# A change to a kernel

A Trainium2 kernel in raw Bass for eight cores. Each change is traced through the code before it is run; then its result is given, and at the end why.

## The inputs

From the reference program:

~~~python
D_MODEL = 1024
BATCH = 1
SEQ = 1024
DEPTH = 1
CTX_LEN = 256
GRID_W = 64
POOL_WIDTH = D_MODEL
POOL_GROUPS = 4
POOL_GROUP_DIM = POOL_WIDTH // POOL_GROUPS
POOL_WINDOWS = (2, 4, 8, 16)
N_HEADS = 16
QK_NOPE = 128
QK_ROPE = 64
V_DIM = 128
Q_LORA = 256
KV_LORA = 128
MLA_WIDTH = N_HEADS * V_DIM
ROPE_THETA = 10000.0
Q_BLOCK = 128
NORM_EPS = 1e-6
IN_SPLITS = (POOL_WIDTH, POOL_WIDTH, Q_LORA, KV_LORA + QK_ROPE, MLA_WIDTH, D_MODEL, D_MODEL)
IN_WIDTH = sum(IN_SPLITS)
kernel_name = "hybrid_pool_mla_prefix_dit_block"
_drawn_inputs = setup_inputs
def setup_inputs(seed: int = 0) -> dict:
    key = jax.random.key(seed)
    ks = jax.random.split(key, 20)
    f32 = jnp.float32
    n = lambda k, shape, s: jax.random.normal(k, shape, f32) * s
    return {
        "x": n(ks[0], (BATCH, SEQ, D_MODEL), 1.0),
        "c": n(ks[1], (BATCH, D_MODEL), 1.0),
        "ctx": n(ks[2], (BATCH, CTX_LEN, D_MODEL), 1.0),
        "c_ctx": n(ks[3], (D_MODEL,), 1.0),
        "ada_w": n(ks[4], (DEPTH, D_MODEL, 3 * D_MODEL), D_MODEL ** -0.5),
        "ada_b": n(ks[5], (DEPTH, 3 * D_MODEL), 0.02),
        "norm_g": 1.0 + n(ks[6], (DEPTH, D_MODEL), 0.05),
        "w_in": n(ks[7], (DEPTH, D_MODEL, IN_WIDTH), D_MODEL ** -0.5),
        "b_gate": n(ks[8], (DEPTH, 2 * D_MODEL), 0.02),
        "w_pool": n(ks[9], (DEPTH, POOL_GROUPS, POOL_GROUP_DIM, POOL_GROUP_DIM), POOL_GROUP_DIM ** -0.5),
        "pool_scale": 1.0 + n(ks[10], (DEPTH, POOL_WIDTH), 0.1),
        "q_norm_g": 1.0 + n(ks[11], (DEPTH, Q_LORA), 0.05),
        "w_qb": n(ks[12], (DEPTH, Q_LORA, N_HEADS * (QK_NOPE + QK_ROPE)), Q_LORA ** -0.5),
        "kv_norm_g": 1.0 + n(ks[13], (DEPTH, KV_LORA), 0.05),
        "w_kvb": n(ks[14], (DEPTH, KV_LORA, N_HEADS * (QK_NOPE + V_DIM)), KV_LORA ** -0.5),
        "w_proj_pool": n(ks[15], (DEPTH, POOL_WIDTH, D_MODEL), POOL_WIDTH ** -0.5),
        "w_proj_mla": n(ks[16], (DEPTH, MLA_WIDTH, D_MODEL), MLA_WIDTH ** -0.5),
        "w_out": n(ks[17], (DEPTH, D_MODEL, D_MODEL), D_MODEL ** -0.5),
        "final_g": 1.0 + n(ks[18], (D_MODEL,), 0.05),
    }
def setup_inputs(seed=0):
    import zlib
    import numpy as np
    out = dict(_drawn_inputs(seed))
    spreads = {}
    factors = {'ctx': 8.0,
     'ada_b': 4.093,
     'norm_g': 2.679,
     'b_gate': 8.0,
     'q_norm_g': 8.0,
     'kv_norm_g': 8.0}
    for name, (base, spread) in spreads.items():
        noise = np.random.default_rng([zlib.crc32(name.encode()), seed]).standard_normal(out[name].shape)
        drawn = base * np.exp(spread * noise) if base else spread * noise
        out[name] = __import__('jax').numpy.asarray(drawn.astype(out[name].dtype))
    for name, factor in factors.items():
        out[name] = (out[name] * factor).astype(out[name].dtype)
    return out
~~~

## The kernel

This version passes the check below. Parts that the changes do not touch are left out, as marked.

~~~python
from contextlib import ExitStack
import numpy as np
import concourse.bass as bass
from concourse import mybir
F32 = mybir.dt.float32
F32R = mybir.dt.float32r
BF16 = mybir.dt.bfloat16
ACT = mybir.ActivationFunctionType
ALU = mybir.AluOpType
AX_X = mybir.AxisListType.X
CORES = 8
P = 128
D = 1024
KT = D // P
# ... lines 15 to 18 left out
NKT = XT + CT
# ... lines 20 to 26 left out
ROPE = 64
RH = ROPE // 2
VD = 128
QL = 256
QLT = QL // P
KVL = 128
KVW = KVL + ROPE
# ... lines 34 to 36 left out
HALO = max(WINDOWS) // 2
LO_ROWS = 32
HALO_ROWS = 2 * LO_ROWS
QKT = KT // 4
# ... lines 41 to 45 left out
O_GM = O_KV + KVW
# ... lines 47 to 59 left out
STEP_UNITS = [[("gm", 0)], [("mix", 0), ("gp", 0)], [("gp", 1)], [("gm", 1)], [("pp", 0)], [("pp", 1)],
              [("mp", 0)], [("pm", 0), ("pm", 1)], [("gm", 2)], [("mp", 1)], [("gm", 3)], [("pm", 2)], [("pm", 3)],
              [], [("mm", 0)], [("pm", 4), ("gate", 0), ("pm", 5), ("gate", 1)]]
TAIL_UNITS = [("mm", 1), ("pm", 6), ("pm", 7), ("wo", 0)]
HALVED = ("mm", 0)
UNIT_PIECES = {"gm": 2, "gp": 2, "mp": 2, "mm": 2, "pp": 2, "pm": 1, "mix": 1, "wo": 4, "gate": 0}
RAW_KINDS = ("scale", "shift", "x", "qn", "qr", "kb", "mix", "gate")
# ... lines 67 to 74 stand in the diff
    for units in STEP_UNITS + [TAIL_UNITS]:
        for kind, n in units:
            pieces += [(kind, n * UNIT_PIECES[kind] + j) for j in range(UNIT_PIECES[kind])]
            if (kind, n) in GATE_AFTER:
                pieces.append(("gate", GATE_AFTER[kind, n]))
    return pieces
PIECES = stream_order()
# ... lines 82 to 88 stand in the diff
HALF_AT = {p: n for n, p in enumerate(HALVES)}
def unit_pieces(unit):
    kind, n = unit
    return [(kind, n * UNIT_PIECES[kind] + j) for j in range(UNIT_PIECES[kind])]
def step_pieces(h):
    units = STEP_UNITS[h] if h < HEADS else TAIL_UNITS if h == HEADS else []
    pieces = [p for u in units for p in unit_pieces(u) if p in SPLIT_AT]
# ... lines 96 to 100 left out
POOL_LOW = {("qa", 0), ("u", 0), ("u", 1), ("u", 2)}
# ... lines 102 to 113 left out
def w_uses():
    uses = [("kv", t) for t in range(NKT - 1)] + [("qa", 0), ("kv", NKT - 1)]
# ... lines 116 to 142 left out
T_USES += [("qn", n) for n in range(HEADS // 4)] + [("q2", n) for n in range(HEADS // 4)]
T_AT = {u: n for n, u in enumerate(T_USES)}
T_PT = len(T_USES)
T_ELSEWHERE = [T_AT["win", n] for n in (2, 3)]
PT_CHUNKS = ((0, 4), (4, 8), (8, NKT))
LATENT_CHUNKS = PT_CHUNKS
# ... lines 149 to 155 stand in the diff
ROW_AT = {r: n for n, r in enumerate(ROWS)}
TANH = [u for u in W_USES if u[0] in ("gm", "gp", "mp", "mm")]
TANH_AT = {u: n for n, u in enumerate(TANH)}
TURNED = [u for u in W_USES if u[0] in ("zT", "zpT", "yT")]
TURNED_AT = {u: n for n, u in enumerate(TURNED)}
TURNED_KINDS = ("zT", "zpT", "yT")
# ... lines 162 to 174 left out
def build_program(nc, k):
    with ExitStack() as ctx:
# ... lines 177 to 190 left out
        gain = sb("gain", [P, KT, 2])
        ssq = sb("ssq", [P, NKT + 1])
        rms = sb("rms", [P, NKT + 1])
        rstd = sb("rstd", [P, NKT + 1])
# ... lines 195 to 215 left out
        with ExitStack() as place:
            hT = sb("hT", [P, KT, P], place=place)
        row = sb("row", [P, 2, BANK])
        with ExitStack() as place:
            wc = sb("wc", [P, KT, 2, KVW], F32R, place)
# ... lines 221 to 231 left out
        with ExitStack() as place:
            wkv = sb("wkv", [P, KT, KVW], place=place)
            kv = sb("kv", [P, NKT, KVW], place=place)
# ... lines 235 to 239 left out
        with ExitStack() as place:
            xr = sb("xr", [P, D], place=place)
            xh = sb("xh", [P, D], place=place)
        hTH = sb("hTH", [P, KT, P], F32R)
        hTL = sb("hTL", [P, KT, P], F32R)
        with ExitStack() as early:
            with ExitStack() as place:
                wx = sb("wx", [P, KT, 2, KVW], F32R, place)
# ... lines 248 to 252 left out
            sb("wx_place", [P, 2 * KT * KVW], place=early)
            with ExitStack() as place:
                wg = sb("wg", [P, KT, KVW], place=place)
# ... lines 256 to 260 left out
            xhH = sb("xhH", [P, D], F32R, early)
            win = sb("win", [P, 2, GROUPS * P], F32R, early)
            with ExitStack() as place:
                kvb = sb("kvb", [P, 2, KVW], place=place)
            qr = sb("qr", [P, HEADS, ROPE], place=early)
            qnT = sb("qnT", [P, QLT, P], place=early)
            with ExitStack() as place:
                junk = sb("junk", [P, D], BF16, place)
                qn = sb("qn", [P, QL], place=place)
                kvrow = sb("kvrow", [P, KVW], place=place)
# ... lines 271 to 322 left out
        dve_step = sem("dve_step")
# ... lines 324 to 333 left out
        wg_rdy = sem("wg_rdy")
        wgH_rdy = sem("wgH_rdy")
        wgL_rdy = sem("wgL_rdy")
        ssq_rdy = sem("ssq_rdy")
        rms_rdy = sem("rms_rdy")
# ... lines 339 to 341 left out
        xhL_rdy = sem("xhL_rdy")
# ... lines 343 to 352 left out
        hTH_rdy = sem("hTH_rdy")
        hTL_rdy = sem("hTL_rdy")
# ... lines 355 to 403 left out
        def wait_used(eng, p):
            kind, j = p
            if kind in ("scale", "shift"):
                eng.wait_ge(rows_ps, j + 1 + 4 * (kind == "shift"))
            elif kind == "qn":
                eng.wait_ge(t_ps, T_AT["qn", 2 * j + 1] + 1)
# ... lines 410 to 415 left out
            else:
                last = {"qr": 1, "mix": 1}.get(kind, j if kind in ("u", "qa", "pm") else j // 2)
# ... lines 418 to 436 left out
        def t_freed(n):
            return n + 1 - sum(1 for u in T_USES[:n + 1] if u[0] == "qn")
# ... lines 439 to 443 left out
        def turned_rows(m):
            place = (psO[:], psW[0][:], psW[1][:], s_bank(2))[m] if m < 4 else psO[:]
            return place[:, 0:2 * QKT]
# ... lines 447 to 452 left out
        def low_part(engine, p, parts=1):
            engine.wait_ge(hi_rdy, SPLIT_AT[p] + 1)
            step = PW // parts
            for c in range(0, PW, step):
                cols = slice(c, c + step)
                last = engine.tensor_tensor(lo(p)[:, cols], raw(p)[:, cols], hi(p)[:, cols].bitcast(F32), ALU.subtract)
            return last
        def l_dve_count(u):
            return min(u + 1, L_KR) + max(0, u + 1 - L_Q)
        @block.sync
        def _(sp):
            def piece(p):
                i = AT[p]
                if i >= NR:
# ... lines 467 to 473 stand in the diff
                        sp.wait_ge(gate_used, 2 * (j + 1))
                    else:
                        wait_used(sp, old)
                source = k.xk[p[1]] if p[0] == "x" else k.stream[STREAM_AT[p]]
                sp.dma_start(raw(p), source).then_inc(raw_in[i % NR], 16)
            def row_of(r):
                n = ROW_AT[r]
                if n == 0:
                    sp.wait_ge(hTL_rdy, 1)
                if n >= 2:
                    sp.wait_ge(w_free, W_AT[ROWS[n - 2]] + 1)
                sp.dma_start(row[:, n % 2, :], k.rows[n:n + 1, :].to_broadcast([P, BANK])).then_inc(row_in[n % 2], 16)
            sp.dma_start(vt[:], k.vt).then_inc(vt_in, 16)
            for p in PIECES:
# ... lines 488 to 494 stand in the diff
                    sp.dma_start(cinv[:], k.cinv).then_inc(tab_in, 16)
                if p == ("gm", 2):
                    sp.wait_ge(l_ps, L_END)
                    sp.dma_start(wv[:], k.wv).then_inc(wv_in, 16)
                if p == ("mix", 0):
                    row_of(("mix", 0))
# ... lines 501 to 503 left out
                if p == ("gate", 3):
                    wait_used(sp, ("pp", 3))
                    sp.dma_start(gate[:], k.gate_b.to_broadcast([P, D])).then_inc(gate_in, 16)
                piece(p)
            sp.wait_ge(pv_ps, PAIRS)
            sp.dma_start(xo[:], k.xk[0][:, 0:D]).then_inc(end_in, 16)
            sp.dma_start(fg[:], k.final_g.to_broadcast([P, D])).then_inc(end_in, 16)
            for c, half_rdy in enumerate((out0_rdy, out1_rdy)):
                sp.wait_ge(half_rdy, 1)
                cc = slice(c * BANK, (c + 1) * BANK)
                sp.dma_start(k.out[:, cc], resg[:, cc]).then_inc(out_done, 16)
            sp.wait_ge(out_done, 32)
        @block.gpsimd
        def _(pool):
            def low(p):
                if p in SPLIT_AT and lo_on_pool(p):
                    low_part(nc.gpsimd, p, POOL_PARTS).then_inc(lo_pool, 1)
            nc.gpsimd.memset(ones[:], 1.0).then_inc(ones_rdy, 1)
# ... lines 522 to 527 stand in the diff
            low(("qa", 0))
            low(("u", 0))
            low(("u", 1))
            pool.wait_ge(ctokH_rdy, 1)
            for t in range(0, NKT, 2):
                last = nc.gpsimd.tensor_tensor(ctokL[:, t:t + 2, :], cn[:, t:t + 2, :],
                                               ctokH[:, t:t + 2, :].bitcast(F32), ALU.subtract)
# ... lines 535 to 537 left out
            nc.gpsimd.tensor_tensor(q2[:, 0:half, 1, :], qr[:, 0:half, :], q2[:, 0:half, 0, :].bitcast(F32),
                                    ALU.subtract).then_inc(q2L_rdy, 1)
# ... lines 540 to 544 left out
        def _(act):
            settle = Settled(act, act_step)
            def copy(out, x, scale=1.0):
                return nc.scalar.activation(out, x, ACT.Copy, scale=scale)
            def high(p):
# ... lines 550 to 553 left out
                copy(hi(p), raw(p)).then_inc(hi_rdy, 1)
            def ada_rows(m):
                act.wait_ge(rows_ps, m + 1)
                j = m % 4
                if m == 4:
                    act.wait_ge(ada_ps, 4)
                copy(ada_row[:, j * GD:(j + 1) * GD], s_bank(j % 2 if m < 4 else 2)[:, 0:GD]).then_inc(rows_rdy, 1)
            def turned_x(n):
                act.wait_ge(t_ps, n + 1)
                if n >= XB:
                    act.wait_ge(w_ps, (n - XB) // 2 + 1)
                copy(xTH[:, n % XB, :], psT[n % 2][:]).then_inc(t_hi, 1)
            def windowed(pair):
                for n in range(4 * pair, 4 * pair + 4):
# ... lines 568 to 573 left out
                    for kt in (n % 4 * 2, n % 4 * 2 + 1):
                        nc.scalar.activation(gtH[:, :, kt, :], window_sums(n, kt), ACT.Identity, scale=gain[:, kt, 0:1]
                                             ).then_inc(gtH_rdy, 1)
            def latents_out(u):
                act.wait_ge(l_ps, u + 1)
                t0, t1 = LATENT_CHUNKS[u]
                copy(cTH[:, t0 * P:t1 * P], s_bank(u % 3)[:, 0:(t1 - t0) * P]).then_inc(l_act, 1)
            act.wait_ge(vt_in, 16)
            nc.scalar.activation(th_c[:].rearrange("p a j -> p j a"),
                                 vt[:, V_C:V_C + 2 * KT].rearrange("p (j a) -> p j a", j=2), ACT.Tanh, scale=0.5
# ... lines 584 to 586 left out
            ada_rows(0)
            for j in range(4):
                if j < 3:
                    ada_rows(j + 1)
                else:
                    turned_x(0)
                    turned_x(1)
                act.wait_ge(wg_rdy, j + 1)
                q = slice(j * QKT, (j + 1) * QKT)
                copy(wx[:, q, 0, :], wg[:, q, :]).then_inc(wgH_rdy, 1)
            def square(t):
                rows = P
                if t < NKT:
                    wait_raw(act, ("x", t // 2))
                    src = x_tile(t)
                else:
# ... lines 603 to 611 stand in the diff
                act.wait_ge(ssq_rdy, done)
                rows = P if t0 < NKT else HALO_ROWS
                nc.scalar.activation(rms[0:rows, t0:t0 + n], ssq[0:rows, t0:t0 + n], ACT.Sqrt, scale=1.0 / D,
                                     bias=eps[0:rows, 0:1]).then_inc(rms_rdy, 1)
            turned_x(2)
# ... lines 617 to 645 stand in the diff
            high(("u", 0))
            act.wait_ge(kvb_ps, 1)
            copy(kvrow[0:2, :], psO[0:2, 0:KVW]).then_inc(kvrow_rdy, 1)
            act.wait_ge(w_ps, W_AT["qa", 0] + 1)
            settle(nc.scalar.activation(junk[:, 0:QL], bank(("qa", 0))[:, 0:QL], ACT.Square, accum_out=qss[:, 0:1]))
            nc.scalar.activation(qss[:, 1:2], qss[:, 0:1], ACT.Sqrt, scale=1.0 / QL, bias=eps[:, 0:1]
# ... lines 652 to 654 left out
            def query(n):
                act.wait_ge(t_ps, T_AT["qn", n] + 1)
                copy(qnope[:, 4 * n:4 * n + 4, :], psT[T_AT["qn", n] % 2][:].rearrange("p (a n) -> p a n", n=P)
# ... lines 658 to 663 left out
            nc.scalar.activation(lrms[:], lss[:], ACT.Sqrt, scale=1.0 / KVL, bias=eps[:, 0:1]).then_inc(lrms_rdy, 1)
            act.wait_ge(cn_rdy, 1)
            copy(ctokH[:], cn[:]).then_inc(ctokH_rdy, 1)
# ... lines 667 to 671 left out
            copy(krH[:], kr[:].unsqueeze(2).to_broadcast([P, NKT, 2, ROPE])).then_inc(krH_rdy, 1)
            high(("u", 2))
            for u in range(L_KR, L_Q):
                act.wait_ge(l_ps, u + 1)
                t0, b = 2 * (u - L_KR), s_bank(u % 3)
                copy(k2H[:, t0 * P:(t0 + 2) * P], b[:, 0:2 * P])
                copy(k2L[:, t0 * P:(t0 + 2) * P], b[:, 2 * P:4 * P]).then_inc(l_act, 1)
            for n in range(HEADS // 4):
                if n == 1:
                    act.wait_ge(qr_rdy, 2)
                    copy(q2[:, :, 0, :], qr[:]).then_inc(q2H_rdy, 1)
                u = L_Q + n
                act.wait_ge(l_ps, u + 1)
                nc.scalar.activation(qtH[:, 4 * n:4 * n + 4, :], s_bank(u % 3).rearrange("p (a n) -> p a n", a=4),
                                     ACT.Identity, scale=vt[:, V_KG:V_KG + 1]).then_inc(l_act, 1)
# ... lines 687 to 697 left out
            def turned_weights(h, c):
# ... lines 699 to 703 left out
                copy(ptH[:, t0:t1, (h % 2) * P:(h % 2 + 1) * P],
                     psT[(T_PT + n) % 2][:, 0:(t1 - t0) * P].rearrange("p (a n) -> p a n", n=P)).then_inc(t_hi, 1)
            def latent_out(pair):
# ... lines 707 to 709 left out
                nc.scalar.activation(olat[:], psO[:, 0:2 * P], ACT.Identity, scale=kgh[:, 0:1]).then_inc(olat_rdy, 1)
            def turned(use):
                act.wait_ge(w_ps, W_AT[use] + 1)
                copy(turned_tiles(use)[0], bank(use)[:].rearrange("p (a n) -> p a n", n=P)).then_inc(turnedH, 1)
            def tanh_of(use):
# ... lines 715 to 723 left out
                nc.scalar.activation(dst, src, ACT.Tanh, scale=0.5).then_inc(th_rdy, 1)
# ... lines 725 to 774 left out
            nc.scalar.activation(frms[:, 1:2], frms[:, 0:1], ACT.Sqrt, scale=1.0 / D, bias=eps[:, 0:1]
                                 ).then_inc(frms_rdy, 1)
            act.wait_ge(frms_rdy, 3)
            nc.scalar.activation(resg[:, BANK:D], resg[:, BANK:D], ACT.Identity, scale=frms[:, 2:3]
                                 ).then_inc(out1_rdy, 1)
        @block.vector
        def _(dve):
            settle = Settled(dve, dve_step)
            tt, stt, ts = nc.vector.tensor_tensor, nc.vector.scalar_tensor_tensor, nc.vector.tensor_scalar
            def sub_hi(out, x, h):
                return tt(out, x, h.bitcast(F32), ALU.subtract)
# ... lines 786 to 789 left out
            settle(nc.vector.memset(cond32[:], 0.0))
            dve.wait_ge(vt_in, 16)
            ts(qgs[:], vt[:, V_QG:V_QG + QLT], SCALE, None, ALU.mult)
            ts(kgh[:], vt[:, V_KG:V_KG + 1], 0.5, None, ALU.mult)
            dve.wait_ge(th_c_rdy, 1)
            stt(out=cond[:].rearrange("p a j -> p j a"), in0=th_c[:].rearrange("p a j -> p j a"), scalar=1.0,
                in1=vt[:, V_C:V_C + 2 * KT].rearrange("p (j a) -> p j a", j=2), op0=ALU.add, op1=ALU.mult
# ... lines 797 to 802 left out
            def turned_x(n):
                dve.wait_ge(t_hi, n + 1)
                sub_hi(xTL[:, n % XB, :], psT[n % 2][:], xTH[:, n % XB, :]).then_inc(t_free, 1)
            def modulation(m):
                dve.wait_ge(ada_ps, m + 1)
                q = slice(m % 4 * QKT, (m % 4 + 1) * QKT)
                bias = (V_SC if m < 4 else V_SH) + m % 4 * QKT
                out = (mod_scale if m < 4 else mod_shift)[:, q, :]
                parts = turned_rows(m).rearrange("p (a j) -> p a j", j=2)
                step = stt(out=out, in0=parts, scalar=0.5,
                           in1=vt[:, bias:bias + QKT].unsqueeze(2).to_broadcast([P, QKT, 2]), op0=ALU.mult,
# ... lines 814 to 817 left out
                settle(step)
                ng = V_NG + m * QKT
                stt(out=gain[:, q, :], in0=out, scalar=1.0,
                    in1=vt[:, ng:ng + QKT].unsqueeze(2).to_broadcast([P, QKT, 2]), op0=ALU.add, op1=ALU.mult
                    ).then_inc(scale_rdy, 1)
                dve.wait_ge(scale_rdy, m + 1)
# ... lines 824 to 837 stand in the diff
                    turned_x(1)
                modulation(j)
                gained_weights(j)
                gained_low(j)
            def latents_of(t):
                dve.wait_ge(w_ps, W_AT["kv", t] + 1)
                ps = bank(("kv", t))
                settle(ts(kv[:, t, :], ps[:, 0:KVW], rstd[:, t:t + 1], None, ALU.mult))
                stt(out=kv[:, t, :], in0=ps[:, KVW:2 * KVW], scalar=rstd[:, t:t + 1], in1=kv[:, t, :], op0=ALU.mult,
                    op1=ALU.add).then_inc(w_free, 1)
            def windowed(pair):
                for n in range(4 * pair, 4 * pair + 4):
                    dve.wait_ge(gtH_rdy, 2 * n + 2)
                    for kt in (n % 4 * 2, n % 4 * 2 + 1):
                        last = stt(out=gtL[:, :, kt, :], in0=window_sums(n, kt), scalar=gain[:, kt, 0:1],
                                   in1=gtH[:, :, kt, :].bitcast(F32), op0=ALU.mult, op1=ALU.subtract)
                    last.then_inc(win_free if pair else t_free, 1)
            def own_tokens(j):
                dve.wait_ge(shift_rdy, j + 1)
                for kt in range(j * QKT, (j + 1) * QKT):
                    last = ts(hT[:, kt, :], psS[:, kt * P:(kt + 1) * P], gain[:, kt, 0:1], mod_shift[:, kt, 0:1],
                              ALU.mult, ALU.add)
                if j == 3:
                    last.then_inc(hT_rdy, 1)
# ... lines 862 to 869 stand in the diff
            ts(xr[:], x_tile(0), rstd[:, 0:1], None, ALU.mult).then_inc(xr_rdy, 1)
# ... lines 871 to 910 stand in the diff
            dve.wait_ge(kvb_ps, 2)
            settle(nc.vector.tensor_copy(kvb[:].rearrange("p a n -> p (a n)"), s_bank(2)[:, 0:2 * KVW]))
            latents_of(NKT - 1)
            dve.wait_ge(w_ps, W_AT["qnT", 0] + 1)
            for i in range(QLT):
                last = ts(qnT[:, i, :], bank(("qnT", 0))[:, i * P:(i + 1) * P], qgs[:, i:i + 1], None, ALU.mult)
# ... lines 917 to 919 left out
            tt(kv[:, 0:XT, :], kv[:, 0:XT, :], kvb[:, 0:1, :].to_broadcast([P, XT, KVW]), ALU.add)
            tt(kv[:, XT:, :], kv[:, XT:, :], kvb[:, 1:2, :].to_broadcast([P, CT, KVW]), ALU.add).then_inc(kv_rdy, 1)
            def branch_in(g):
                dve.wait_ge(w_ps, W_AT["u", g] + 1)
                ts(pooled[:, g * GD:(g + 1) * GD], bank(("u", g))[:, 0:GD], cinv[:, g:g + 1], None, ALU.mult
# ... lines 925 to 929 left out
            settle(nc.vector.reciprocal(lrstd[:], lrms[:]))
            tt(cn[:], kv[:, :, 0:KVL], lrstd[:].unsqueeze(2).to_broadcast([P, NKT, KVL]), ALU.mult).then_inc(cn_rdy, 1)
            dve.wait_ge(tab_in, 32)
            branch_in(0)
            first, second = kv[:, 0:XT, KVL:KVL + RH], kv[:, 0:XT, KVL + RH:KVW]
            tt(rtmp[:, 0], first, kcs[:, 0], ALU.mult)
            tt(rtmp[:, 1], second, kcs[:, 1], ALU.mult)
            tt(rtmp[:, 2], second, kcs[:, 0], ALU.mult)
            settle(tt(rtmp[:, 3], first, kcs[:, 1], ALU.mult))
            tt(kr[:, 0:XT, 0:RH], rtmp[:, 0], rtmp[:, 1], ALU.subtract)
            tt(kr[:, 0:XT, RH:ROPE], rtmp[:, 2], rtmp[:, 3], ALU.add)
            nc.vector.tensor_copy(kr[:, XT:, :], kv[:, XT:, KVL:KVW]).then_inc(kr_rdy, 1)
            for u in range(L_KR):
                dve.wait_ge(l_act, u + 1)
                t0, t1 = LATENT_CHUNKS[u]
                sub_hi(cTL[:, t0 * P:t1 * P], s_bank(u % 3)[:, 0:(t1 - t0) * P], cTH[:, t0 * P:t1 * P]
# ... lines 946 to 948 left out
            tt(krL[:], kr[:].unsqueeze(2).to_broadcast([P, NKT, 2, ROPE]), krH[:].bitcast(F32), ALU.subtract
               ).then_inc(krL_rdy, 1)
            def rotate(c):
# ... lines 952 to 955 left out
                cos, sin = (kcs[:, i, 0:1, :].to_broadcast([P, 8, RH]) for i in range(2))
                tt(rtmp[:, 0], ps[:, :, 0], cos, ALU.mult)
                tt(rtmp[:, 1], ps[:, :, 1], sin, ALU.mult)
                tt(rtmp[:, 2], ps[:, :, 1], cos, ALU.mult)
                tt(rtmp[:, 3], ps[:, :, 0], sin, ALU.mult).then_inc(w_free, 1)
                dve.wait_ge(w_free, W_AT["qr", c] + 1)
                h8 = slice(8 * c, 8 * c + 8)
                tt(qr[:, h8, 0:RH], rtmp[:, 0], rtmp[:, 1], ALU.subtract)
                tt(qr[:, h8, RH:ROPE], rtmp[:, 2], rtmp[:, 3], ALU.add).then_inc(qr_rdy, 1)
# ... lines 965 to 967 left out
            def query_low(n):
                dve.wait_ge(l_act, L_Q + n + 1)
                stt(out=qtL[:, 4 * n:4 * n + 4, :], in0=s_bank((L_Q + n) % 3).rearrange("p (a n) -> p a n", a=4),
                    scalar=vt[:, V_KG:V_KG + 1], in1=qtH[:, 4 * n:4 * n + 4, :].bitcast(F32), op0=ALU.mult,
                    op1=ALU.subtract).then_inc(l_dve, 1)
# ... lines 973 to 979 left out
            sub_hi(q2[:, half:, 1, :], qr[:, half:, :], q2[:, half:, 0, :]).then_inc(q2L_rdy, 1)
# ... lines 981 to 998 left out
            def turned_weights(h, c):
# ... lines 1000 to 1002 left out
                cols = slice((h % 2) * P, (h % 2 + 1) * P)
                sub_hi(ptL[:, t0:t1, cols], psT[(T_PT + n) % 2][:, 0:(t1 - t0) * P].rearrange(
# ... lines 1005 to 1009 left out
            def evacuate(use):
                kind, n = use
                ps = bank(use)
                cc = slice(n % 2 * BANK, (n % 2 + 1) * BANK)
                if kind not in TURNED_KINDS:
                    dve.wait_ge(w_ps, W_AT[use] + 1)
                if kind == "o":
                    dve.wait_ge(e_rdy, 2 * n + 2)
                    settle(nc.vector.reciprocal(rinv[:, 2 * n:2 * n + 2], sums[:, 2 * n:2 * n + 2]))
                    for j in range(2):
                        h = 2 * n + j
                        s = slice(h % HG * P, (h % HG + 1) * P)
                        last = stt(out=z[:, s], in0=ps[:, j * P:(j + 1) * P], scalar=rinv[:, h:h + 1],
                                   in1=sg[:, h // HG % 2, s], op0=ALU.mult, op1=ALU.mult)
                    last.then_inc(w_free, 1)
                elif kind in TURNED_KINDS:
                    dve.wait_ge(turnedH, TURNED_AT[use] + 1)
                    H, L = turned_tiles(use)
                    sub_hi(L, ps[:].rearrange("p (a n) -> p a n", n=P), H).then_inc(w_free, 1)
# ... lines 1029 to 1031 left out
                elif kind == "mix":
                    r = wait_row(use)
                    tt(pooled[:, cc], ps[:], r, ALU.mult).then_inc(w_free, 1)
                elif kind == "gm":
                    dve.wait_ge(th_rdy, TANH_AT[use] + 1)
                    stt(out=sg[:, n % 2, :], in0=th[:], scalar=1.0, in1=ps[:], op0=ALU.add, op1=ALU.mult
                        ).then_inc(w_free, 1)
                elif kind == "gp":
                    dve.wait_ge(th_rdy, TANH_AT[use] + 1)
                    stt(out=th[:], in0=th[:], scalar=1.0, in1=ps[:], op0=ALU.add, op1=ALU.mult).then_inc(w_free, 1)
                    dve.wait_ge(w_free, W_AT[use] + 1)
                    stt(out=pooled[:, cc], in0=th[:], scalar=0.5, in1=pooled[:, cc], op0=ALU.mult, op1=ALU.mult
# ... lines 1044 to 1046 left out
                elif kind in ("mp", "mm"):
                    r = wait_row(use)
                    wait_th(dve, TANH_AT[use])
                    tt(th[:], ps[:], r, ALU.add).then_inc(w_free, 1)
                elif kind == "pm":
                    if n < 2:
                        nc.vector.tensor_copy(ymla[:, cc], ps[:]).then_inc(w_free, 1)
                    else:
                        tt(ymla[:, cc], ymla[:, cc], ps[:], ALU.add).then_inc(w_free, 1)
                elif kind == "gate":
                    if n == 0:
                        dve.wait_ge(gate_in, 16)
                    stt(out=gate[:, cc], in0=ps[:], scalar=0.5, in1=gate[:, cc], op0=ALU.mult, op1=ALU.add
                        ).then_inc(w_free, 1)
            def gate_sum(j):
                wait_raw(dve, ("gate", j))
                for a in range(2):
                    w, c = raw(("gate", j))[:, a * D:(a + 1) * D], cond[:, 2 * j + a, 0:1]
                    if j == 0 and a == 0:
                        wait_used(dve, ("pp", 3))
                        ts(gacc[:], w, c, None, ALU.mult).then_inc(gate_used, 1)
                        continue
                    dve.wait_ge(gate_used, 2 * j + a)
                    stt(out=gacc[:], in0=w, scalar=c, in1=gacc[:], op0=ALU.mult, op1=ALU.add).then_inc(gate_used, 1)
            def gated_pool(c):
                dve.wait_ge(th_rdy, TANH_AT["mp", c] + 1)
                cc = slice(c * BANK, (c + 1) * BANK)
                stt(out=ypool[:, cc], in0=th[:], scalar=1.0, in1=ypool[:, cc], op0=ALU.add, op1=ALU.mult
                    ).then_inc(mp_rdy, 1)
            for h in range(HEADS):
# ... lines 1077 to 1091 left out
                if h in GATE_STEPS:
                    gate_sum(GATE_STEPS.index(h))
# ... lines 1094 to 1100 left out
            def merged_base(c):
                cc = slice(c * BANK, (c + 1) * BANK)
                dve.wait_ge(th_rdy, TANH_AT["mm", c] + 1)
                settle(stt(out=ymla[:, cc], in0=mmt[:, cc], scalar=1.0, in1=ymla[:, cc], op0=ALU.add, op1=ALU.mult))
                tt(ypool[:, cc], ypool[:, cc], ymla[:, cc], ALU.add).then_inc(base_rdy, 1)
            def merged(c):
                cc, use = slice(c * BANK, (c + 1) * BANK), ("pm", 6 + c)
                dve.wait_ge(base_rdy, c + 1)
                dve.wait_ge(w_ps, W_AT[use] + 1)
                stt(out=ymla[:, cc], in0=mmt[:, cc], scalar=1.0, in1=bank(use)[:], op0=ALU.add, op1=ALU.mult
                    ).then_inc(w_free, 1)
                dve.wait_ge(w_free, W_AT[use] + 1)
                tt(ymla[:, cc], ymla[:, cc], ypool[:, cc], ALU.add).then_inc(y_rdy, 1)
# ... lines 1114 to 1126 left out
            for i, (c0, c1) in enumerate(END_PARTS):
                cc = slice(c0, c1)
                dve.wait_ge(r_ps, i + 1)
                settle(stt(out=res[:, cc], in0=end_bank(i), scalar=0.5, in1=gate[:, cc], op0=ALU.mult, op1=ALU.mult))
                tt(res[:, cc], res[:, cc], xo[:, cc], ALU.add).then_inc(res_rdy, 1)
                dve.wait_ge(res_rdy, i + 1)
                settle(tt(resg[:, cc], res[:, cc], fg[:, cc], ALU.mult))
# ... lines 1134 to 1138 left out
            ts(resg[:, 0:BANK], resg[:, 0:BANK], frms[:, 2:3], None, ALU.mult).then_inc(out0_rdy, 1)
        @block.tensor
        def _(pe):
# ... lines 1142 to 1149 left out
            def t_bank(n):
                if n >= 2:
                    old = n - 4 if n - 2 in T_ELSEWHERE else n - 2
                    if old < T_PT and T_USES[old][0] == "qn":
# ... lines 1154 to 1162 left out
            def turn_rows(m):
                pe.wait_ge(rows_rdy, m + 1)
                if m == 0:
                    pe.wait_ge(pick_rdy, 1)
                if m > 4:
                    pe.wait_ge(shift_rdy, m - 4)
                for i in range(QKT):
                    o = m % 4 * QKT + i
                    last = mm(turned_rows(m)[:, 2 * i:2 * (i + 1)], ada_row[:, o * P:(o + 1) * P], pick[:], start=True,
                              stop=True)
                last.then_inc(ada_ps, 1)
            def ada(m):
                p = ("scale" if m < 4 else "shift", m % 4)
                wait_raw(pe, p)
                if m == 0:
                    pe.wait_ge(cond32_rdy, 1)
                if m in (2, 3) or m > 4:
                    pe.wait_ge(rows_rdy, m - 1 if m < 4 else m)
                ps = s_bank(m % 2 if m < 4 else 2)
                for kt in range(KT):
                    q = slice(kt % QUADS * QUAD, (kt % QUADS + 1) * QUAD)
                    last = mm(ps[q, 0:GD], cond32[:, kt, :], raw(p)[:, kt * GD:(kt + 1) * GD], start=(kt < QUADS),
                              stop=(kt >= KT - QUADS))
                last.then_inc(rows_ps, 1)
                if 0 < m < 4:
                    turn_rows(m - 1)
            def warm(n):
                for _ in range(n):
                    mm(psT[1][:, 0:P], ones[:].to_broadcast([P, P]), ones[:].to_broadcast([P, P]), start=True,
# ... lines 1192 to 1194 left out
            for m in range(4):
                ada(m)
                warm(WARM_BETWEEN[m])
            def latents_of(t):
                if t:
                    pe.wait_ge(wgL_rdy, 4 if t < XT else 8)
                pe.wait_ge(t_free, 2 * t + 2)
                w = wx if t < XT else wc
                ps = w_bank(("kv", t))
                for kt in range(KT):
                    if t == 0 and kt % QKT == 0:
                        pe.wait_ge(wgL_rdy, kt // QKT + 1)
                    b, f = (2 * t + kt // 4) % XB, slice(kt % 4 * P, (kt % 4 + 1) * P)
                    mm(ps[:, 0:2 * KVW], xTH[:, b, f], w[:, kt].rearrange("p a n -> p (a n)"), start=(kt == 0),
                       stop=False)
                    last = mm(ps[:, 0:KVW], xTL[:, b, f], w[:, kt, 0, :], start=False, stop=(kt == KT - 1))
                last.then_inc(w_ps, 1)
# ... lines 1212 to 1216 left out
                        kt = 4 * half + f
                        last = turn(ps[:, f * P:(f + 1) * P], x_tile(t)[:, kt * P:(kt + 1) * P])
                    last.then_inc(t_ps, 1)
            pe.wait_ge(const_in, 16)
            turn_tokens(0)
            turn_rows(3)
# ... lines 1223 to 1238 stand in the diff
                if n in (0, 1):
                    t_bank(T_AT["win", n])
                if n == 4:
                    pe.wait_ge(w_free, W_AT["qr", 1] + 1)
                if n in (6, 7):
                    pe.wait_ge(t_free, t_freed(T_AT["q2", n - 4]))
                ps = window_bank(n)
                for i in range(2):
                    kt = n % 4 * 2 + i
                    c, q = slice(kt * P, (kt + 1) * P), slice(2 * pair * P, 2 * (pair + 1) * P)
# ... lines 1249 to 1251 left out
                    last = mm(out, xhH[:, c], win[:, 1, q], start=False, stop=True)
                last.then_inc(win_ps if pair else t_ps, 1)
            def branch_in(g):
# ... lines 1255 to 1261 left out
                for kt in range(KT):
                    w = slice(kt * GD, (kt + 1) * GD)
# ... lines 1264 to 1267 left out
            for kt in range(KT):
                last = mm(psO[0:2, 0:KVW], mod_shift[:, kt, :], wkv[:, kt, :], start=(kt == 0), stop=(kt == KT - 1))
            last.then_inc(kvb_ps, 1)
            p = ("qa", 0)
            wait_lo(pe, p)
            pe.wait_ge(hTL_rdy, 1)
            ps = w_bank(p)
            for kt in range(KT):
                w = slice(kt * QL, (kt + 1) * QL)
                last = mm3(nc, ps[:, 0:QL], hTH[:, kt, :], hTL[:, kt, :], hi(p)[:, w], lo(p)[:, w], kt == 0,
# ... lines 1278 to 1280 left out
            for j in range(2):
                last = mm(s_bank(2)[:, j * KVW:(j + 1) * KVW], ident[0:2, j:j + 1].to_broadcast([2, P]),
                          kvrow[0:2, :], start=True, stop=True)
            last.then_inc(kvb_ps, 1)
            latents_of(NKT - 1)
            ps = w_bank(("qnT", 0))
            pe.wait_ge(w_free, W_AT["qa", 0] + 1)
            for i in range(QLT):
                last = turn(ps[:, i * P:(i + 1) * P], qn[:, i * P:(i + 1) * P])
            last.then_inc(w_ps, 1)
            pe.wait_ge(xrL_rdy, 1)
            pe.wait_ge(xhL_rdy, 1)
# ... lines 1293 to 1305 left out
            for n in range(HEADS // 4):
                p = ("qn", n // 2)
                wait_raw(pe, p)
                ps = t_bank(T_AT["qn", n])
# ... lines 1310 to 1357 left out
            def scores(h):
# ... lines 1359 to 1364 left out
                for c0, c1 in S_CHUNKS:
                    out, c = psS[:, c0:c1], slice(c0, c1)
# ... lines 1367 to 1407 left out
            def project(use, H, L, tiles=range(KT)):
                kind, n = use
                ps = w_bank(use)
                for kt in tiles:
# ... lines 1412 to 1415 left out
                    w = slice(f * BANK, (f + 1) * BANK)
# ... lines 1417 to 1419 left out
            def project_group(use, heads=range(HG)):
# ... lines 1421 to 1424 left out
                for f in heads:
                    w = slice(f * BANK, (f + 1) * BANK)
# ... lines 1427 to 1429 left out
            def work(use):
# ... lines 1431 to 1445 left out
                elif kind == "mix":
# ... lines 1447 to 1450 left out
                    for g in (2 * n, 2 * n + 1):
                        for a in range(2):
                            w = slice((2 * g + a) * GD, (2 * g + a + 1) * GD)
# ... lines 1454 to 1456 left out
                elif kind == "gate":
# ... lines 1458 to 1460 left out
                    mm(ps[:], ones[:].to_broadcast([P, P]), gacc[:, n * BANK:(n + 1) * BANK], start=True,
# ... lines 1462 to 1467 left out
                else:
                    project(use, hTH, hTL, range(4, KT) if use == HALVED else range(KT))
            for h in range(HEADS):
# ... lines 1471 to 1478 left out
                if h + 1 < HEADS and HALVED in STEP_UNITS[h + 1]:
                    project(HALVED, hTH, hTL, range(4))
# ... lines 1481 to 1483 left out
            project(("mm", 1), hTH, hTL, range(0, 2))
            turn_weights(HEADS - 1, (2,))
            project(("mm", 1), hTH, hTL, range(2, 4))
            values(PAIRS - 1)
            project(("mm", 1), hTH, hTL, range(4, 5))
            work(("o", PAIRS - 1))
            project(("mm", 1), hTH, hTL, range(5, 6))
            work(("zT", HEADS // HG - 1))
            project(("mm", 1), hTH, hTL, range(6, KT))
# ... lines 1493 to 1496 left out
            for a in range(2):
                pe.wait_ge(w_free, W_AT["yT", a] + 1)
                for c in range(2):
                    p = ("wo", 2 * a + c)
                    wait_lo(pe, p)
                    for i, (c0, c1) in enumerate(END_PARTS):
                        if c0 // BANK != c:
                            continue
                        for f in range(4):
                            kt, w = 4 * a + f, slice(f * BANK + c0 - c * BANK, f * BANK + c1 - c * BANK)
# ... lines 1507 to 1524 left out
def windows(core):
    own = np.arange(core * P, (core + 1) * P)
    halo = np.concatenate([own[0] - HALO + np.arange(HALO), own[-1] + 1 + np.arange(HALO)])
    win = np.zeros((P, 2, GROUPS, P), np.float32)
    inv = np.zeros((P, GROUPS), np.float32)
    for g, w in enumerate(WINDOWS):
# ... lines 1531 to 1533 left out
        edge = (halo[:, None] >= a) & (halo[:, None] < b)
        win[0:2 * HALO, 1, g] = edge
        win[LO_ROWS:LO_ROWS + 2 * HALO, 1, g] = edge
# ... lines 1537 to 1541 left out
def kernel(x, c, ctx, c_ctx, ada_w, ada_b, norm_g, w_in, b_gate, w_pool, pool_scale, q_norm_g, w_qb,
# ... lines 1543 to 1556 left out
    w_kv = np.concatenate([w_in[:, O_KV:O_KV + KVL], w_in[:, O_KV + KVL:O_KV + KVW][:, rot]], axis=1)
    def piece(p):
        kind, j = p
        if kind in ("scale", "shift"):
            return feature_tiles(ada_w, 0, KT, {"shift": 0, "scale": D}[kind] + j * GD, GD)
# ... lines 1562 to 1565 left out
        if kind == "qa":
            return feature_tiles(w_in, 0, KT, O_QA, QL)
        if kind == "qn":
# ... lines 1569 to 1587 left out
    shared = {
        "stream": np.stack([piece(p) for p in STREAMED]),
        "vt": np.concatenate(vectors).reshape(V_END, P).T, "ident": np.eye(P, dtype=np.float32),
        "wkv": feature_tiles(w_kv, 0, KT, 0, KVW).reshape(P, KT, KVW),
        "wv": heads_kv[:, :, NOPE:],
        "rows": np.concatenate([scale_rows, b_gate.reshape(4, BANK)]),
# ... lines 1594 to 1596 left out
    for core in range(CORES):
        order = [(core + i) % XT for i in range(XT)]
        tiles = [x[t * P:(t + 1) * P] for t in order] + [ctx[t * P:(t + 1) * P] for t in range(CT)]
        xh = np.zeros((HALO_ROWS, D), np.float32)
        for r in (0, LO_ROWS):
            for i in range(HALO):
                before, after = core * P - HALO + i, (core + 1) * P + i
                if before >= 0:
                    xh[r + i] = x[before]
                if after < SEQ:
                    xh[r + HALO + i] = x[after]
        win, cinv = windows(core)
        kcs = np.stack([np.stack([table[t * P:(t + 1) * P] for t in order], axis=1) for table in (cos, sin)], axis=1)
        own = {"xk": np.stack(tiles).reshape(NKT // 2, 2, P, D).transpose(0, 2, 1, 3).reshape(NKT // 2, P, 2 * D),
               "xh": xh, "win": win, "cinv": cinv, "kcs": kcs}
# ... lines 1612 to 1620 left out
~~~

## The check

Each version is built for the chip and then run in the instruction-level simulator with its race detector on. The run must end, and the outputs must be finite and agree with the reference within bounds. A version can fail by a data race, a semaphore race, a deadlock, NaN or inf, wrong values, a read of memory that it has not written, or a refusal by the build. The simulator fills memory that was never written with NaN and refuses most reads of bytes that still belong to an earlier tile. The race detector takes semaphore waits and drains, with what follows from them, as order. Queue order serves between TensorE's matmuls and transposes, except in the row-tile case below; on another engine it does not order a compute instruction's write after an earlier compute instruction's read, whatever the distance. It also counts as data races, when nothing orders them, two engines on one PSUM bank and 32-partition quadrant, reads included; two matmuls from different row tiles of one tiling mode into one bank and quadrant; and two Pool instructions in which different Q7 cores both read or both write the same 16 partitions, the cores being counted from each operand's start partition. A wait on an engine's compute instruction covers its earlier compute instructions. Most reads of SBUF or PSUM bytes last written under another tensor's name are refused, padding included.

## Change 1, to the kernel above

~~~diff
--- before.py
+++ after.py
@@ -67,8 +67,8 @@
 GATE_AFTER = {("gm", 3): 0, ("pm", 2): 1, ("pm", 3): 2, ("mm", 0): 3}
 GATE_STEPS = (11, 12, 13, 14)
 LATE_STEP = 12
-FIRST_PIECES = [("scale", 0), ("scale", 1), ("scale", 2), ("scale", 3), ("x", 0), ("shift", 0), ("x", 1), ("x", 2),
-                ("shift", 1), ("shift", 2), ("x", 3), ("shift", 3), ("x", 4), ("qa", 0), ("u", 0), ("qn", 0),
+FIRST_PIECES = [("scale", 0), ("scale", 1), ("scale", 2), ("scale", 3), ("x", 0), ("shift", 0), ("x", 1), ("shift", 1),
+                ("x", 2), ("shift", 2), ("x", 3), ("shift", 3), ("x", 4), ("qa", 0), ("u", 0), ("qn", 0),
                 ("qn", 1), ("qr", 0), ("u", 1), ("kb", 0), ("u", 2), ("u", 3)]
 def stream_order():
     pieces = list(FIRST_PIECES)
@@ -82,7 +82,6 @@
 AT = {p: i for i, p in enumerate(PIECES)}
 SPLIT = [p for p in PIECES if p[0] not in RAW_KINDS]
 SPLIT_AT = {p: j for j, p in enumerate(SPLIT)}
-CTX_WEIGHTS = (3, 4, 5, 6)
 HIGH_AFTER = {8: [("qa", 0)]}
 HALVES = [p for p in PIECES if p[0] in ("gm", "gp", "mp", "mm", "pp", "wo") and p[1] % UNIT_PIECES[p[0]] < (
     2 if p[0] == "wo" else 1)]
@@ -149,7 +148,7 @@
 L_KR = len(LATENT_CHUNKS)
 L_Q = L_KR + NKT // 2
 L_END = L_Q + HEADS // 4
-SHIFT_AFTER = (4, 6, 7, 8)
+SHIFT_AT = (2, 4, 6, 8)
 END_PARTS = ((0, BANK), (BANK, BANK + BANK // 2), (BANK + BANK // 2, D))
 S_CHUNKS = ((0, 512), (512, 1024), (1024, KEYS))
 ROWS = [("mix", 0), ("mix", 1), ("mp", 0), ("mp", 1), ("mm", 0), ("mm", 1)]
@@ -467,7 +466,7 @@
                     kind, j = old = PIECES[i - NR]
                     if kind == "x":
                         sp.wait_ge(t_ps, 4 * (j + 1))
-                        sp.wait_ge(ssq_rdy, 2 * (j + 1) + (j > 0))
+                        sp.wait_ge(ssq_rdy, 2 * (j + 1))
                         if j == 0:
                             sp.wait_ge(xr_rdy, 1)
                     elif kind == "gate":
@@ -488,7 +487,7 @@
                 if p == ("scale", 2):
                     sp.dma_start(ident[:], k.ident).then_inc(const_in, 16)
                     sp.dma_start(wkv[:], k.wkv).then_inc(kv_in, 16)
-                if p == ("x", 2):
+                if p == ("qa", 0):
                     sp.dma_start(xh[0:HALO_ROWS, :], k.xh).then_inc(halo_in, 16)
                 if p == ("qr", 0):
                     sp.dma_start(kcs[:], k.kcs).then_inc(tab_in, 16)
@@ -522,6 +521,16 @@
             pool.wait_ge(ones_rdy, 1)
             nc.gpsimd.memset(xhH[HALO_ROWS:P, :].bitcast(F32), 0.0).then_inc(xh_zero, 1)
             pool.wait_ge(xh_zero, 1)
+            pool.wait_ge(wgL_rdy, 4)
+            for j in range(4):
+                q = slice(j * QKT, (j + 1) * QKT)
+                nc.gpsimd.tensor_tensor(wg[:, q, :], wkv[:, q, :], gain[:, q, 1:2].to_broadcast([P, QKT, KVW]),
+                                        ALU.mult).then_inc(wg_rdy, 1)
+                pool.wait_ge(wg_rdy, 5 + j)
+                nc.gpsimd.tensor_copy(wc[:, q, 0, :], wg[:, q, :]).then_inc(wgH_rdy, 1)
+                pool.wait_ge(wgH_rdy, 5 + j)
+                nc.gpsimd.tensor_tensor(wc[:, q, 1, :], wg[:, q, :], wc[:, q, 0, :].bitcast(F32), ALU.subtract
+                                        ).then_inc(wgL_rdy, 1)
             pool.wait_ge(xrH_rdy, 1)
             pool.dma_start(win[:], k.win).then_inc(win_in, 16)
             nc.gpsimd.tensor_tensor(xrL[:], xr[:], xrH[:].bitcast(F32), ALU.subtract).then_inc(xrL_rdy, 1)
@@ -603,9 +612,8 @@
                     act.wait_ge(halo_in, 16)
                     rows = HALO_ROWS
                     src = xh[0:rows, :]
-                n = t + (t > 1) if t < NKT else 2
-                if n:
-                    act.wait_ge(ssq_rdy, n)
+                if t:
+                    act.wait_ge(ssq_rdy, t)
                 nc.scalar.activation(junk[0:rows, :], src, ACT.Square, accum_out=ssq[0:rows, t:t + 1]
                                      ).then_inc(ssq_rdy, 1)
             def root(t0, n, done):
@@ -617,29 +625,19 @@
             turned_x(3)
             square(0)
             square(1)
-            turned_x(4)
-            turned_x(5)
             root(0, 2, 2)
-            turned_x(6)
-            turned_x(7)
-            square(NKT)
-            root(NKT, 1, 3)
             for t in range(2, NKT):
-                if t > 3:
-                    turned_x(2 * t)
-                    turned_x(2 * t + 1)
-                if t in CTX_WEIGHTS:
-                    j = CTX_WEIGHTS.index(t)
-                    act.wait_ge(wg_rdy, 5 + j)
-                    q = slice(j * QKT, (j + 1) * QKT)
-                    copy(wc[:, q, 0, :], wg[:, q, :]).then_inc(wgH_rdy, 1)
+                if t in SHIFT_AT:
+                    ada_rows(4 + SHIFT_AT.index(t))
+                turned_x(2 * t)
+                turned_x(2 * t + 1)
                 square(t)
                 if t % 2:
-                    root(t - 1, 2, t + 2)
-                if t in SHIFT_AFTER:
-                    ada_rows(4 + SHIFT_AFTER.index(t))
+                    root(t - 1, 2, t + 1)
                 for p in HIGH_AFTER.get(t, ()):
                     high(p)
+            square(NKT)
+            root(NKT, 1, NKT + 1)
             act.wait_ge(xrL_rdy, 1)
             act.wait_ge(hT_rdy, 1)
             copy(hTH[:], hT[:]).then_inc(hTH_rdy, 1)
@@ -824,14 +822,13 @@
             def gained_weights(m):
                 if m == 0:
                     dve.wait_ge(kv_in, 16)
-                j, q = m // 4, slice(m % 4 * QKT, (m % 4 + 1) * QKT)
-                tt(wg[:, q, :], wkv[:, q, :], gain[:, q, j:j + 1].to_broadcast([P, QKT, KVW]), ALU.mult
+                q = slice(m * QKT, (m + 1) * QKT)
+                tt(wg[:, q, :], wkv[:, q, :], gain[:, q, 0:1].to_broadcast([P, QKT, KVW]), ALU.mult
                    ).then_inc(wg_rdy, 1)
             def gained_low(m):
-                q = slice(m % 4 * QKT, (m % 4 + 1) * QKT)
+                q = slice(m * QKT, (m + 1) * QKT)
                 dve.wait_ge(wgH_rdy, m + 1)
-                w = wx if m < 4 else wc
-                sub_hi(w[:, q, 1, :], wg[:, q, :], w[:, q, 0, :]).then_inc(wgL_rdy, 1)
+                sub_hi(wx[:, q, 1, :], wg[:, q, :], wx[:, q, 0, :]).then_inc(wgL_rdy, 1)
             for j in range(4):
                 if j == 3:
                     turned_x(0)
@@ -862,8 +859,8 @@
             def inverse_rms(t0, n):
                 rows = P if t0 < NKT else HALO_ROWS
                 settle(nc.vector.reciprocal(rstd[0:rows, t0:t0 + n], rms[0:rows, t0:t0 + n]))
-            for n in range(2, 6):
-                turned_x(n)
+            turned_x(2)
+            turned_x(3)
             dve.wait_ge(rms_rdy, 1)
             inverse_rms(0, 2)
             latents_of(0)
@@ -871,40 +868,35 @@
             dve.wait_ge(xr_rdy, 1)
             nc.vector.tensor_copy(xrH[:], xr[:]).then_inc(xrH_rdy, 1)
             for t in range(2, NKT):
-                if t - 1 in SHIFT_AFTER:
-                    j = SHIFT_AFTER.index(t - 1)
+                if t > 2:
+                    if t % 2 == 0:
+                        dve.wait_ge(rms_rdy, t // 2)
+                        inverse_rms(t - 2, 2)
+                    latents_of(t - 2)
+                turned_x(2 * t)
+                turned_x(2 * t + 1)
+                if t - 1 in SHIFT_AT:
+                    j = SHIFT_AT.index(t - 1)
                     modulation(4 + j)
                     if j == 0:
                         dve.wait_ge(hT_ps, 1)
                     own_tokens(j)
-                if t in CTX_WEIGHTS:
-                    gained_weights(4 + CTX_WEIGHTS.index(t))
-                if t > 2:
-                    turned_x(2 * t)
-                    turned_x(2 * t + 1)
-                if t in CTX_WEIGHTS:
-                    gained_low(4 + CTX_WEIGHTS.index(t))
-                if t == 7:
-                    rows = slice(0, HALO_ROWS)
-                    dve.wait_ge(rms_rdy, 2)
-                    inverse_rms(NKT, 1)
-                    settle(ts(xh[rows, :], xh[rows, :], rstd[rows, NKT:NKT + 1], None, ALU.mult))
-                    settle(nc.vector.tensor_copy(xhH[rows, :], xh[rows, :]))
-                    r = slice(LO_ROWS, HALO_ROWS)
-                    sub_hi(xhH[r, :], xh[r, :], xhH[r, :]).then_inc(xhL_rdy, 1)
-                if t == 2:
-                    continue
-                if t % 2 == 0:
-                    dve.wait_ge(rms_rdy, t // 2 + 1)
-                    inverse_rms(t - 2, 2)
-                latents_of(t - 2)
                 for p in HIGH_AFTER.get(t, ()):
                     low(p)
-            dve.wait_ge(rms_rdy, NKT // 2 + 1)
-            inverse_rms(NKT - 2, 2)
             dve.wait_ge(hTH_rdy, 1)
             sub_hi(hTL[:], hT[:], hTH[:]).then_inc(hTL_rdy, 1)
+            dve.wait_ge(rms_rdy, NKT // 2)
+            inverse_rms(NKT - 2, 2)
             latents_of(NKT - 2)
+            def halo():
+                rows = slice(0, HALO_ROWS)
+                dve.wait_ge(rms_rdy, NKT // 2 + 1)
+                inverse_rms(NKT, 1)
+                settle(ts(xh[rows, :], xh[rows, :], rstd[rows, NKT:NKT + 1], None, ALU.mult))
+                settle(nc.vector.tensor_copy(xhH[rows, :], xh[rows, :]))
+                r = slice(LO_ROWS, HALO_ROWS)
+                sub_hi(xhH[r, :], xh[r, :], xhH[r, :]).then_inc(xhL_rdy, 1)
+            halo()
             dve.wait_ge(qrms_rdy, 1)
             settle(nc.vector.reciprocal(qss[:, 2:3], qss[:, 1:2]))
             ts(qn[:], bank(("qa", 0))[:, 0:QL], qss[:, 2:3], None, ALU.mult).then_inc(w_free, 1)
@@ -1223,16 +1215,16 @@
             turn_tokens(1)
             for t in range(2, NKT):
                 latents_of(t - 2)
-                if t - 1 in SHIFT_AFTER:
-                    turn_rows(4 + SHIFT_AFTER.index(t - 1))
-                if t == 4:
+                if t in SHIFT_AT:
+                    ada(4 + SHIFT_AT.index(t))
+                if t - 1 in SHIFT_AT:
+                    turn_rows(4 + SHIFT_AT.index(t - 1))
+                if t == 3:
                     pe.wait_ge(xr_rdy, 1)
                     for kt in range(KT):
                         last = turn(psS[:, kt * P:(kt + 1) * P], xr[:, kt * P:(kt + 1) * P])
                     last.then_inc(hT_ps, 1)
                 turn_tokens(t)
-                if t in SHIFT_AFTER:
-                    ada(4 + SHIFT_AFTER.index(t))
             latents_of(NKT - 2)
             def windowed(n):
                 pair = n // 4
~~~

### Trace

1. The diff, hunk by hunk.
 - `FIRST_PIECES`: ("shift", 1) and ("x", 2) swap places 7 and 8.
 - `CTX_WEIGHTS` goes; `SHIFT_AFTER = (4, 6, 7, 8)` becomes `SHIFT_AT = (2, 4, 6, 8)`.
 - SP: the wait that frees an x slot becomes `ssq_rdy` 2(j+1); the `xh` DMA moves from ("x", 2) to ("qa", 0).
 - Pool: the four context quarters of `wg` and `wc` come here, on `wg_rdy`, `wgH_rdy`, `wgL_rdy`.
 - ACT: squares are renumbered, the halo square and root go last, `ada_rows` moves earlier, and the `wc` copy goes.
 - DVE: the context weights go, `latents_of` precedes `turned_x`, and the halo block moves from t == 7 to after `hTL` and `latents_of(NKT - 2)`.
 - PE: `ada` goes before `turn_tokens`, at t = 2, 4, 6, 8; the `hT` turns move from t = 4 to t = 3.

2. Can the Pool loop's semaphore counts be confused? Pool first takes `pool.wait_ge(wgL_rdy, 4)`. The fourth `wgL_rdy` is DVE's `gained_low(3)`, which waited for `wgH_rdy` 4, which ACT gave after `wg_rdy` 4. So all earlier increments and waits of those two counts are past. Trip j = 0 raises `wg_rdy` to 5 and waits 5, then does the same for `wgH_rdy`; j = 3 ends at 8. PE's `wgL_rdy` waits of 1 to 4 and of 8 meet a fixed order of increments, so no ambiguity.

3. Are Pool's operands ready and legal? `wkv` and `gain` were read or written by DVE before the fourth `wgL_rdy`. The overwrite of `wg[:, q, :]` follows ACT's and DVE's reads through the same wait. The read of `wg` waits `wg_rdy`, and the read of `wc[:, q, 0, :]` waits `wgH_rdy`. All operands are in SBUF and start at partition 0, so each Q7 core keeps its own 16 partitions. The overlays of `wc` and `wg` lie in left-out lines; nothing is concluded from them.

4. Do the squares still count properly? `square(t)` waits t and raises to t + 1; `square(NKT)` waits 10 and raises to 11. `root(t - 1, 2, t + 1)` needs t + 1 squares. The roots give `rms_rdy` 1 for tiles 0 and 1, 2 to 5 for the other pairs, and 6 for the halo. DVE waits `t // 2` at t = 4, 6, 8 (2, 3, 4), then 5, then 6. These agree. SP's 2(j+1) covers both squares of piece j.

5. Can the earlier `ada(4)` hit a live bank? `turned_rows(3)` is `s_bank(2)`, and `ada(4)` also writes `s_bank(2)`, now at t = 2. PE's `latents_of(0)` runs first and waits `wgL_rdy` up to 4, which follows DVE's `modulation(3)` read. For m = 5, `pe.wait_ge(rows_rdy, ... m)` waits 5, ACT's read after `ada(4)`. At t = 3 `turn_rows(4)` needs `rows_rdy` 5, given by ACT at t = 2, and writes `psO`, whose `modulation(0)` read is long past.

6. Do `hT`'s turns at t = 3 stall? PE waits `xr_rdy`. DVE writes `xr` after `latents_of(0)`, whose matmuls PE issued at t = 2. DVE at t = 3 takes `latents_of(1)`, `turned_x(6)`, `turned_x(7)`, then `modulation(4)` and `hT_ps`. PE has given `latents_of(1)`, `turn_rows(4)`, `hT_ps` and the tokens by then. At t = 5 `turn_rows(5)` needs `shift_rdy` 1, from DVE's t = 3; at t = 9 `turn_rows(7)` needs 3, from t = 7. No cycle.

7. Does ACT block at t = 2? `ada_rows(4)` waits `rows_ps` 5, from `ada(4)`, before `turn_tokens(2)`, and `ada_ps` 4, from `turn_rows(3)`. Neither needs ACT's later work. The middle trip t = 6 is alike: `ada(6)` needs `rows_rdy` 6, given at t = 4.

8. Does the moved halo still find `xh` intact? The allocations read:
 `with ExitStack() as place: xr = sb("xr", [P, D], place=place); xh = sb("xh", [P, D], place=place)`
 and then `hTH = sb("hTH", [P, KT, P], F32R)` and `hTL = sb("hTL", [P, KT, P], F32R)`.
 The place is closed when `hTH` and `hTL` are allocated, and these four lines stand together. Each tensor holds 1024 four-byte elements, 4096 bytes per partition. With `xr` at offset A, `xh` is at A + 4096; the released space gives `hTH` A and `hTL` A + 4096. So `hTL` takes the bytes of `xh`. ACT's `act.wait_ge(xrL_rdy, 1)` before `copy(hTH[:], hT[:])` fits this: it holds the write until Pool has finished with `xr`.

9. In which order are those bytes now touched? SP loads `xh` at ("qa", 0). ACT's `square(NKT)` reads it, and ACT then does `copy(hTH...)`, giving `hTH_rdy`. DVE then runs
 `dve.wait_ge(hTH_rdy, 1)` and `sub_hi(hTL[:], hT[:], hTH[:]).then_inc(hTL_rdy, 1)`,
 which writes all 128 partitions of `hTL`. Only after `latents_of(NKT - 2)` does `halo()` run
 `settle(ts(xh[rows, :], xh[rows, :], rstd[rows, NKT:NKT + 1], None, ALU.mult))` with rows 0 to 63.
 Its input was last written under the name `hTL`. In the old version the halo ran at t == 7, ahead of the `hTL` write, so the overlay was sound there.

10. Could the load of `xh` land after the `hTL` write and save the read? No: ACT waits `halo_in` 16 in `square(NKT)`, before `hTH_rdy`. The Trainium skill's DMA page says the full increment means the data has landed. On every schedule `hTL` therefore overwrites the halo.

11. What else follows? `halo()` also writes `xh`, so it would spoil `hTL` for the ("qa", 0) matmuls. PE waits there for `hTL_rdy` and the low pieces, among others, but not for `xhL_rdy`, so that write and PE's read are also unordered. That is a possible race, and its read may come later or earlier than the halo multiply. The refused read occurs in the halo multiply on all schedules.

12. The remaining piece order: `shift` 1 at place 7 is needed at t = 4 and `x` 2 at place 8 at t = 4 too; ("qa", 0) is needed at t = 8. NR is in left-out lines, yet the old pieces it waits for are used earlier on PE, ACT and DVE, so nothing points to a hang.

13. Weighing: the counts, the Pool work and the earlier shift rows hold on the printed lines. The halo's move past the `hTL` write breaks the overlay of `xh`, with certainty if the released place is reused as the code arranges. The forecast is a refused read of `xh`, whose bytes now hold `hTL`; the race between the halo write and PE's `hTL` reads ranks second, and wrong values third.

Verdict before the run: it reads memory that it has not written, or goes out of bounds (chance of passing: 4 in 100).

### Result

The version failed with a data race.

~~~text
RaceCondition: Single-core race (core 0)
WRITE(xh) without proper synchronization with prior op READ(hTL) which is PE instruction #369, but this WRITE is only synchronized with PE instructions through #358.
Prior Instruction I-2027 :  PE Matmult out=[dt.float32@psW1_set:[[512, 128], [1, 256]]] in=[dt.float32r@whi_set:[[8192, 128], [1, 256]], dt.float32r@hTL_set:[[1024, 128], [1, 128]]] start_tensor_calc=False stop_tensor_calc=False tile_size=(128, 128) tile_position=(0, 0) 
Current Instruction I-1089 : DVE TensorScalarPtr wait:S[dve_step]>=20 out=[dt.float32@xh_set:[[1024, 64], [1, 1024]]] in=[dt.float32@xh_set:[[1024, 64], [1, 1024]], dt.float32@rstd_set+10:[[11, 64], [1, 1]]] op0=AluOpType.mult reverse0=False op1=AluOpType.bypass reverse1=False apply_transpose=False is_tensor_scalar_addr=False is_scalar_tensor_tensor=False is_tensor_tensor_scan=False negate_second_output=False  update:S[dve_step]++1
~~~

## Trying a fix

Step 11 names this race: the WRITE is the first multiply of `halo()` on `xh`, the READ is PE #369 of `hTL` for ("qa", 0), while DVE is ordered only through PE #358. The repair must finish `halo()` before `hTL` is written.

~~~diff
--- before.py
+++ after.py
@@ -884,9 +884,4 @@
                 for p in HIGH_AFTER.get(t, ()):
                     low(p)
-            dve.wait_ge(hTH_rdy, 1)
-            sub_hi(hTL[:], hT[:], hTH[:]).then_inc(hTL_rdy, 1)
-            dve.wait_ge(rms_rdy, NKT // 2)
-            inverse_rms(NKT - 2, 2)
-            latents_of(NKT - 2)
             def halo():
                 rows = slice(0, HALO_ROWS)
@@ -898,4 +893,9 @@
                 sub_hi(xhH[r, :], xh[r, :], xhH[r, :]).then_inc(xhL_rdy, 1)
             halo()
+            dve.wait_ge(rms_rdy, NKT // 2)
+            inverse_rms(NKT - 2, 2)
+            dve.wait_ge(hTH_rdy, 1)
+            sub_hi(hTL[:], hT[:], hTH[:]).then_inc(hTL_rdy, 1)
+            latents_of(NKT - 2)
             dve.wait_ge(qrms_rdy, 1)
             settle(nc.vector.reciprocal(qss[:, 2:3], qss[:, 1:2]))
~~~

ACT gives `rms_rdy` 6 before it waits for anything that DVE now does later, so no cycle arises. The settled reciprocal of `inverse_rms(NKT - 2, 2)` stands between the last read of `xh` and the write of `hTL`, which DVE queue order alone would not separate. The `rms_rdy` wait of 5 after 6 is harmless. The main risk is a second fault in the Pool weights or the earlier shift rows, resting on left-out overlays. Chance of passing: 85 in 100.

The patched version passed the check.

The run confirms that `halo()` placed before the `hTL` write cures the fault (not run on a chip); no single hunk was tested alone, so the moved `inverse_rms(NKT - 2, 2)` is not proven necessary. The patch gives up the change's order of `hTL` ahead of the halo: that write now waits for `rms_rdy` 6 and the halo work. ACT's late halo square, the `xh` load at ("qa", 0) and the Pool weights stay. The try's "must" is too strong: `xh` with bytes of its own, not given back to `hTL`, would also part the two tensors. Whether SBUF has room for that rests on left-out lines, and it was not tried.

## Why change 1 failed

The rule is the check's: a write after another engine's read needs a wait that covers the read. A DVE wait on an earlier PE matmul does not cover a later one, and the ("qa", 0) products come after everything that DVE had waited for.

Before the change, program order at t == 7 put every use of `xh` ahead of the `hTL` write, and the settle of `inverse_rms(NKT - 2, 2)` stood between them.

A chip would be harmed: by the code the halo multiply always takes `hTL` values as input, and the Trainium skill's big-picture page calls unsynced access to the same memory a real hazard (not run).

The trace in hindsight. Steps 8 to 10 found the overlay and the order, and step 11 named the reported pair. The error is the word "possible" in step 11, "That is a possible race, and its read may come later or earlier than the halo multiply"; the remark on timing is true but does not make the race less certain. Step 13 then ranked it second.

It was assumed that a race depends on timing. The detector takes waits and drains as order. DVE's waits between the `hTL` write and the halo multiply are `rms_rdy` 5, `w_ps` for ("kv", 8), `rms_rdy` 6 and its own settles; none follows a ("qa", 0) matmul. So the pair is unordered on every schedule, as certain as the stale read.

Both faults meet at one instruction, which reads and writes `xh`. The printed code does not say which check speaks first; the message shows that the race did. The rank that step 13 gave the refused read over the race was therefore unearned.

The stale read that the trace ranked first is absent from the patched version: there `halo()` precedes the `hTL` write. The counts in step 4 hold there too, since ACT's squares and roots are untouched and DVE only takes `rms_rdy` 6 before 5.

To carry over. When a block that writes a tensor moves past the first write of another tensor in the same bytes, list the writing engine's waits and drains after that point: a compute reader that none of them covers, directly or through what follows from them, and that is not itself ordered after the block's write, is a certain race for the detector, not a possible one, unless another check stops the run first.
